# A change to a kernel

A Trainium2 kernel in Tile. Each change is traced through the code before it is run; then its result is given, and at the end why.

## The inputs

From the reference program:

~~~python
D_MODEL = 1024
BATCH = 1
SEQ = 1024
DEPTH = 1
HEAD_DIM = 64
A_GROUPS = 12
A_WIDTH = A_GROUPS * HEAD_DIM
A_CHUNK = 128
B_BLOCKS = 12
B_WIDTH = 768
B_BLOCK_DIM = B_WIDTH // B_BLOCKS
B_CONV = 4
RG_C = 8.0
C_HEADS = 12
C_WIDTH = C_HEADS * HEAD_DIM
C_CONFIGS = ((128, 1), (512, 4), (2048, 16))
ATT_BLOCK = 128
N_BUCKETS = 32
MAX_DISTANCE = 2048
N_BRANCH = 3
D_FF = 2816
FFN_CONV = 3
EPS = 1e-6
NEG_INF = -1e30
IN_COLS = 2 * A_WIDTH + 2 * B_WIDTH + 3 * C_WIDTH + N_BRANCH * D_MODEL
kernel_name = "hybrid_gated_parallel_mixers"
_first_inputs = setup_inputs
~~~

The reference program's inputs, by name, type and shape:

~~~text
x: float32 [1, 1024, 1024]
c: float32 [1, 1024]
w_ada: float32 [1, 1024, 6144]
b_ada: float32 [1, 6144]
norm1: float32 [1, 1024]
w_in: float32 [1, 1024, 8448]
a_ln: float32 [1, 768]
a_ws: float32 [1, 12, 128, 128]
a_bs: float32 [1, 12, 128]
b_conv_w: float32 [1, 4, 768]
b_conv_b: float32 [1, 768]
b_wa: float32 [1, 12, 64, 64]
b_ba: float32 [1, 768]
b_wx: float32 [1, 12, 64, 64]
b_bx: float32 [1, 768]
b_lam: float32 [1, 768]
rel_table: float32 [32, 12]
p_a: float32 [1, 768, 1024]
p_b: float32 [1, 768, 1024]
p_c: float32 [1, 768, 1024]
w_out: float32 [1, 1024, 1024]
norm2: float32 [1, 1024]
f_wgate: float32 [1, 1024, 2816]
f_wup: float32 [1, 1024, 2816]
f_conv_w: float32 [1, 3, 2816]
f_conv_b: float32 [1, 2816]
f_wdown: float32 [1, 2816, 1024]
final_norm: float32 [1024]
~~~

## The kernel

This version passes the check below. Parts that the changes do not touch are left out, as marked.

~~~python
import math
from contextlib import ExitStack
import numpy as np
import concourse.bass as bass
import concourse.tile as tile
from concourse import mybir
from concourse._compat import with_exitstack
from concourse.masks import make_identity
F32 = mybir.dt.float32
F32R = mybir.dt.float32r
BF16 = mybir.dt.bfloat16
AF = mybir.ActivationFunctionType
OP = mybir.AluOpType
PSUM = bass.MemoryType.PSUM
DRAM = bass.MemoryType.DRAM
P = 128
S = 1024
D = 1024
KD = D // P
NT = S // P
HALF = 512
W = 768
KW = W // P
NH = 12
# ... lines 25 to 27 left out
EPS = 1e-6
COL = dict(au=0, av=768, bx=1536, bg=2304, cq=3072, ck=3840, cv=4608, z=5376)
RW = 384
CSPLIT = 4
# ... lines 32 to 41 left out
def shape_constants():
# ... lines 43 to 46 left out
    add = np.zeros((2, RW), np.float32)
    for cfg, (ok, dil) in enumerate(((near, 1), (near | hop, 4))):
        bucket = _t5_bucket(np.maximum(delta, 0) * dil)
        onehot[bucket[ok], cfg, np.arange(RW)[ok]] = 1.0
        add[cfg] = np.where(ok, 0.0, BIG)
    add[1] += np.where(near & hop, -math.log(2.0), 0.0).astype(np.float32)
    return {"k_onehot": onehot, "k_add": np.ascontiguousarray(np.broadcast_to(add[None], (P, 2, RW)))}
def bcast_rows(ap, parts, n):
    return bass.AP(tensor=ap.tensor, offset=ap.offset, ap=[[0, parts], [1, n]])
@with_exitstack
def trunk(ctx: ExitStack, tc: tile.TileContext, I: dict, out: bass.AP, dbg=None):
    nc = tc.nc
    pe, act, dve, pool = nc.tensor, nc.scalar, nc.vector, nc.gpsimd
    for n in ("w_ada", "b_ada", "norm1", "w_in", "a_ln", "a_ws", "a_bs", "b_conv_w", "b_conv_b", "b_wa", "b_ba",
              "b_wx", "b_bx", "b_lam", "p_a", "p_b", "p_c", "w_out", "norm2", "f_wgate", "f_wup", "f_conv_w",
              "f_conv_b", "f_wdown", "x"):
        I[n] = I[n][0]
    x = I["x"]
    const = ctx.enter_context(tc.tile_pool(name="const", bufs=1))
    dram = ctx.enter_context(tc.tile_pool(name="dram", bufs=1, space=DRAM))
    ring = ctx.enter_context(tc.tile_pool(name="ring", bufs=1))
# ... lines 68 to 78 left out
    z_scr = {n: rows_scr(n, KW) for n in ("au", "bx", "bg")}
    qk_scr = {n: [dram.tile(sh, F32, name=f"{n}{h}_scr") for h in range(NH)]
              for n, sh in (("q", [2, 2, HD, S]), ("k", [2, HD, S]))}
    g_scr = rows_scr("g", 3 * KD)
    o_scr = {b: rows_scr(f"o{b}", KW) for b in "abc"}
    x2_scr = rows_scr("x2", NT)
    ff_scr = rows_scr("ff", KF)
    def rstd_of(ms, eps_, pl):
        t = pl.tile([P, 1], F32, name="rstd", tag="rstd", bufs=4)
        pool.tensor_scalar(t, ms, eps_, None, op0=OP.add)
        pool.tensor_tensor(t, t, mhalf[:, :1], op=OP.pow)
        return t
    def split_to(h, l, src, l_eng, h_eng=None):
        if h_eng is dve:
            dve.tensor_copy(h, src)
        else:
            act.activation(h, src, AF.Copy)
        l_eng.tensor_tensor(l, src, h.bitcast(F32), op=OP.subtract)
    def kview(w, c0, n, r0=0, r1=None):
        return w[r0:r1, c0:c0 + n].rearrange("(k p) c -> p k c", p=P)
    def raw_tile(view, shape):
        raw = ring.tile([P] + shape, F32, tag="raw", bufs=4, name="raw")
        nc.sync.dma_start(raw, view)
        return raw
    def ring_split(src, shape, l_eng):
        h = ring.tile([P] + shape, F32R, tag="wh", bufs=8, name="wh")
        l = ring.tile([P] + shape, F32R, tag="wl", bufs=8, name="wl")
        split_to(h, l, src, l_eng)
        return h, l
# ... lines 108 to 154 stand in the diff
            j = 0
            for k in range(4):
                th, tl = tcomb[tn][k]
                for a, b in ((wh, th), (wh, tl), (wl, th)):
# ... lines 159 to 165 stand in the diff
            pass
    def unit_ts(gb, tcomb, views, ot):
        raws = [raw_tile(v, [4, 256]) for v in views]
# ... lines 169 to 176 stand in the diff
                    banks[t2][bk] = gb()
                if outs[t2] is None:
                    outs[t2] = ot()
                for i in range(2):
                    t = 2 * t2 + i
                    sl = slice(t * P, t * P + P)
                    j = 0
                    for k in range(4):
                        th, tl = tcomb[tn][k]
                        wh, wl = wc[k // 2]
                        for a, b in ((th, wh), (th, wl), (tl, wh)):
                            pe.matmul(banks[t2][bk][:, 256 * i:256 * i + 256], a[:, sl], b[:, k % 2, :],
# ... lines 189 to 195 stand in the diff
    def gb1(bk=None):
        return pp.tile([P, HALF], F32, tag="g", bufs=6, name="g")
    def mb1():
# ... lines 199 to 227 stand in the diff
        pool.memset(rows, 0.0)
        r0 = 0
        for n_, ap in parts:
            nc.gpsimd.dma_start(rows[r0:r0 + ap.shape[0]], ap)
            at[n_] = r0
            r0 += ap.shape[0]
        return rows
    def vec(n_):
        return I[n_].rearrange("(k p) -> k p", p=P)
    def taps(n_):
        return I[n_].rearrange("j (k p) -> (j k) p", p=P)
    rows0 = row_block([("b_ada", vec("b_ada")), ("norm1", vec("norm1")), ("norm2", vec("norm2")),
                       ("b_conv_w", taps("b_conv_w")), ("b_conv_b", vec("b_conv_b")), ("b_ba", vec("b_ba")),
                       ("b_bx", vec("b_bx")), ("b_lam", vec("b_lam"))], "rows0")
    rows1 = row_block([("f_conv_w", taps("f_conv_w")), ("f_conv_b", vec("f_conv_b")), ("a_bs", I["a_bs"])], "rows1")
    act.activation(crow, crow, AF.Silu)
    pt = mb1()
    pe.transpose(pt[:, :8], crow, ident[:8, :8])
    cond = const.tile([P, 8], F32, name="cond")
    dve.tensor_copy(cond, pt[:, :8])
    cols = []
    for rows in (rows0, rows1):
        pt = mb1()
        pe.transpose(pt[:, :P], rows, ident)
        col = const.tile([P, P], F32, name=f"cols{len(cols)}")
        dve.tensor_copy(col, pt[:, :P])
        cols.append(col)
# ... lines 255 to 258 left out
    def ada_part(pl, third, q):
        acc = pl.tile([P, 256], F32, tag="adaa", bufs=1, name="adaa")
        col = third * D + 256 * q
        for kh in range(2):
            wt = raw_tile(kview(I["w_ada"], col, 256, 512 * kh, 512 * kh + 512), [4, 256])
            for i in range(4):
                k = 4 * kh + i
                if k == 0:
                    dve.tensor_scalar(acc, wt[:, i], cond[:, k:k + 1], None, op0=OP.mult)
                else:
                    dve.scalar_tensor_tensor(acc, wt[:, i], cond[:, k:k + 1], acc, op0=OP.mult, op1=OP.add)
        return acc
    def ada_cols(pl, dst, third, q):
        acc = ada_part(pl, third, q)
        pt = mb1()
        for j in range(2):
            pe.matmul(pt[:, j:j + 1], acc[:, j * P:(j + 1) * P], ones[:, 0:1], start=True, stop=True)
        dve.tensor_tensor(dst[:, 2 * q:2 * q + 2], pt[:, 0:2], c0("b_ada", 8 * third + 2 * q, 2), op=OP.add)
    def rms(xt, pl, junk):
        ms = pl.tile([P, 1], F32, tag="ms", bufs=4, name="ms")
        act.activation(junk, xt, AF.Square, scale=1.0 / math.sqrt(D), accum_out=ms)
        return rstd_of(ms, EPS, pl)
    mod1 = const.tile([P, 2, 8], F32, name="mod1")
    mod2 = const.tile([P, 2, 8], F32, name="mod2")
    def scale_cols(mod, norm, q):
        sl = slice(4 * q, 4 * q + 4)
        dve.scalar_tensor_tensor(mod[:, 0, sl], mod[:, 0, sl], 1.0, c0(norm, 4 * q, 4), op0=OP.add, op1=OP.mult)
    tcomb = {n: [None] * 4 for n in ("B11", "B21", "B22", "T1", "T2", "T3", "T4")}
    def block(tco, pl, name, kk, src, l_eng=pool, h_eng=None):
# ... lines 288 to 301 stand in the diff
        for k in range(1, KD):
            dve.scalar_tensor_tensor(acc, early[third, q, k], cond[:, k:k + 1], acc, op0=OP.mult, op1=OP.add)
        pt = mb1()
# ... lines 305 to 318 stand in the diff
            for i in range(4):
# ... lines 320 to 357 stand in the diff
                    post(m, j + i)
                    continue
                if post:
                    post(m)
                nc.scalar.dma_start(dst[j + i], m.rearrange("p a b -> p (a b)"))
            if between:
                between.pop(0)()
    def func(f, scale=1.0):
        return lambda m: act.activation(m, m, f, scale=scale)
    def project_rows(j):
        cc = [512 * j, 512 * j + 256]
        dsts = [(v_scr, COL["cv"], c, None) if c < W else (av_scr, COL["av"], c - W, AF.Gelu_apprx_tanh) for c in cc]
        views = [kview(I["w_in"], col + c, 256, 512 * kh, 512 * kh + 512)
                 for (_, col, c, _) in dsts for kh in range(2)]
        outs = unit_ts(gb1, tcomb, views, ot2)
        for t2 in range(2):
            for m, (dst, _, c, f) in zip(outs[t2], dsts):
                if f:
                    act.activation(m, m, f)
                for h in range(2):
                    r0 = h * HALF + 2 * t2 * P
                    nc.scalar.dma_start(dst[r0:r0 + 2 * P, c:c + 256].rearrange("(a p) c -> p a c", p=P),
                                        m[:, h].rearrange("p (a c) -> p a c", a=2))
    def bias_tables(pl):
        onehot = pl.tile([NB, 2, RW], F32, name="onehot")
        nc.gpsimd.dma_start(onehot, I["k_onehot"])
        rel = pl.tile([NB, NH], F32, name="rel")
        nc.gpsimd.dma_start(rel, I["rel_table"])
        relx = pl.tile([NB, NH, NB], F32, name="relx")
        dve.tensor_scalar(relx, rel[:, :, None].to_broadcast([NB, NH, NB]), -1.0, None, op0=OP.mult)
        for cfg in range(2):
            addt = pl.tile([P, RW], F32, tag="addt", bufs=2, name="addt")
            nc.gpsimd.dma_start(addt, I["k_add"][:, cfg, :])
            for g in range(3):
# ... lines 392 to 394 left out
                t = pl.tile([P, RW], F32, tag="btab", bufs=2, name="btab")
                dve.tensor_tensor(t, pt[:, :RW], addt, op=OP.add)
                nc.scalar.dma_start(b_scr[cfg * NH + 4 * g:cfg * NH + 4 * g + 4, :]
                                    .rearrange("h (i u) -> (h i) u", u=RW), t)
    def recurrence_consts(rg):
        lam = c0("b_lam", 0, KW)
        sp = rg.tile([P, KW], F32, name="sp")
# ... lines 402 to 405 left out
        dve.tensor_scalar(sp, zz, 0.0, None, op0=OP.max)
        dve.tensor_tensor(zz, zz, lam, op=OP.min)
        act.activation(zz, zz, AF.Exp)
        dve.tensor_scalar(w2, zz, 2.0, None, op0=OP.add)
# ... lines 410 to 412 left out
        dve.tensor_scalar(zz, w2, 2.0 / 19, 2.0 / 17, op0=OP.mult, op1=OP.add)
        for j in range(15, 0, -2):
            dve.tensor_tensor(zz, zz, w2, op=OP.mult)
            dve.tensor_scalar(zz, zz, 2.0 / j, None, op0=OP.add)
        dve.tensor_tensor(zz, zz, w_, op=OP.mult)
        dve.tensor_tensor(sp, sp, zz, op=OP.add)
        spp = rg.tile([P, KW], F32, name="spp")
        spn = rg.tile([P, KW], F32, name="spn")
        dve.tensor_scalar(spp, sp, 8.0, None, op0=OP.mult)
        dve.tensor_scalar(spn, sp, -8.0, None, op0=OP.mult)
        return spp, spn
    def recurrence(rg, ct, spp, spn):
# ... lines 425 to 429 left out
        nc.sync.dma_start(xp[:, 3:], z_scr["bx"][ct])
        bd = rg.tile([P, 2, P], F32, tag="bd", bufs=1, name="bd")
        pool.memset(bd, 0.0)
        for g, wn in enumerate(("b_wa", "b_wx")):
            for b in range(2):
                nc.sync.dma_start(bd[64 * b:64 * b + 64, g, 64 * b:64 * b + 64], I[wn][2 * ct + b])
        xv = rt("xv", "xv")[:, :S]
        dve.tensor_scalar(xv, xp[:, 3:], c0("b_conv_w", 3 * KW + ct), c0("b_conv_b", ct), op0=OP.mult, op1=OP.add)
        for j in range(3):
            dve.scalar_tensor_tensor(xv, xp[:, j:j + S], c0("b_conv_w", j * KW + ct), xv, op0=OP.mult, op1=OP.add)
        rr = rt("rr", "rr")[:, :S]
        ii = rt("ii", "ii")[:, :S]
        for g, (dst, bn) in enumerate(((rr, "b_ba"), (ii, "b_bx"))):
            for h in range(2):
                pt = mb1()
                pe.matmul(pt, bd[:, g, :], xv[:, HALF * h:HALF * h + HALF], start=True, stop=True)
                act.activation(dst[:, HALF * h:HALF * h + HALF], pt, AF.Sigmoid, bias=c0(bn, ct))
        aa = rt("xp", "aa")[:, :S]
        th = rt("th", "th")[:, :S]
        act.activation(aa, rr, AF.Exp, scale=spn[:, ct:ct + 1])
        act.activation(th, rr, AF.Tanh, scale=spp[:, ct:ct + 1])
        dve.tensor_tensor(rr, aa, aa, op=OP.mult)
        dve.scalar_tensor_tensor(th, rr, 1.0, th, op0=OP.add, op1=OP.mult)
# ... lines 453 to 457 left out
        dve.tensor_tensor_scan(hs, aa, xv, 0.0, op0=OP.mult, op1=OP.add)
        gg = rt("rr", "gg")[:, :S]
        nc.sync.dma_start(gg, z_scr["bg"][ct])
        dve.tensor_tensor(gg, gg, hs, op=OP.mult)
        nc.sync.dma_start(o_scr["b"][ct], gg)
    def spatial_gating(sg):
        stats = sg.tile([P, NT, 2], F32, name="stats")
        for t in range(NT):
            row = sg.tile([P, D], F32, tag="vs", bufs=1, name="row")[:, :W]
# ... lines 467 to 472 left out
            rs = rstd_of(mv[:, 1:2], EPS, sg)
            pool.tensor_copy(stats[:, t, 0:1], mv[:, 0:1])
            pool.tensor_copy(stats[:, t, 1:2], rs)
# ... lines 476 to 479 left out
        for ct in range(KW):
            rows = slice(ct * P, ct * P + P)
            wr = sg.tile([P, 2, P], F32, tag="wr", bufs=1, name="wr")
            nc.sync.dma_start(wr, I["a_ws"][2 * ct:2 * ct + 2].rearrange("g t s -> t g s"))
# ... lines 484 to 490 left out
            nc.sync.dma_start(lnb, bcast_rows(I["a_ln"][rows], P, P))
            vs = sg.tile([P, NT, P], F32, tag="vs", bufs=1, name="vs")
            nc.sync.dma_start(vs, av_scr[:, rows].rearrange("(t p) c -> p t c", p=P))
            for t in range(NT):
                dve.tensor_scalar(vs[:, t, :], vs[:, t, :], stats[:, t, 0:1], stats[:, t, 1:2], op0=OP.subtract,
                                  op1=OP.mult)
            dve.tensor_tensor(vs, vs, lnb[:, None, :].to_broadcast([P, NT, P]), op=OP.mult)
            uu = sg.tile([P, S], F32, tag="uu", bufs=1, name="uu")
            nc.sync.dma_start(uu, z_scr["au"][ct])
            sv = sg.tile([P, NT, P], F32, tag="sv", bufs=1, name="sv")
            for i in range(2):
                pt = mb1()
                pe.matmul(pt, wst[:, i, :], vs[:, :, HD * i:HD * i + HD], start=True, stop=True)
                act.activation(sv[:, :, HD * i:HD * i + HD], pt.rearrange("p (n c) -> p n c", c=HD), AF.Identity,
                               bias=c1("a_bs", 2 * ct + i))
            for h in range(2):
                pt = mb1()
                for n in range(4):
                    pe.transpose(pt[:, n * P:(n + 1) * P], sv[:, 4 * h + n, :], ident)
                sl = slice(HALF * h, HALF * h + HALF)
                dve.tensor_tensor(uu[:, sl], uu[:, sl], pt, op=OP.mult)
            nc.sync.dma_start(o_scr["a"][ct], uu)
    g_rows = {2: dram.tile([1, D], F32, name="g1_scr"), 5: dram.tile([1, D], F32, name="g2_scr")}
    def ada_row(pl, third, q, bank):
        row = pl.tile([1, 256], F32, tag="grow", bufs=1, name="grow")
        c = third * D + q * 256
        nc.sync.dma_start(row, I["b_ada"][c:c + 256].rearrange("(o n) -> o n", o=1))
        acc = ada_part(pl, third, q)
        pt = bank()
        pe.matmul(pt[0:1, :256], ones[:, 0:1], acc, start=True, stop=True)
        dve.tensor_tensor(row, row, pt[0:1, :256], op=OP.add)
# ... lines 522 to 528 stand in the diff
        recurrence(rg, 0, spp, spn)
        for j in range(3):
            project_rows(j)
            recurrence(rg, 1 + j, spp, spn)
        project(COL["au"], z_scr["au"], func(AF.Gelu_apprx_tanh))
        recurrence(rg, 4, spp, spn)
        recurrence(rg, 5, spp, spn)
    with tc.tile_pool(name="sg", bufs=1) as sg, tc.tile_pool(name="hl", bufs=1) as hlp:
        def store_heads(name, ix, j, t):
            for i in range(2):
                nc.scalar.dma_start(qk_scr[name][2 * j + i][ix], t[HD * i:HD * i + HD, :])
        def parts(m, scale, eng):
            mf = m.rearrange("p a b -> p (a b)")
            h = hlp.tile([P, S], F32R, tag="hl", bufs=2, name="hl")
            act.activation(h, mf, AF.Copy, scale=scale)
            h = h.bitcast(F32)
            if scale == 1.0:
                eng.tensor_tensor(mf.bitcast(F32R), mf, h, op=OP.subtract)
            else:
                eng.scalar_tensor_tensor(mf.bitcast(F32R), mf, scale, h, op0=OP.mult, op1=OP.subtract)
            return h, mf
        def post_q(m, j):
            for c, src in enumerate(parts(m, -0.125, dve)):
                store_heads("q", (1, c), j, src)
                dst = hlp.tile([P, S], F32, tag="hl", bufs=2, name="hlp")
                act.activation(dst.rearrange("p (t r i) -> p t r i", t=NT, r=4),
                               src.rearrange("p (t i r) -> p t r i", t=NT, r=4), AF.Copy)
                store_heads("q", (0, c), j, dst)
        def post_k(m, j):
            for c, src in enumerate(parts(m, 1.0, pool)):
                store_heads("k", (c,), j, src)
        project(COL["z"], g_scr, func(AF.Sigmoid), j1=4)
        spatial_gating(sg)
        project(COL["cq"], None, post_q)
        project(COL["ck"], None, post_k)
    hd_s = ctx.enter_context(ExitStack())
    hd = hd_s.enter_context(tc.tile_pool(name="hd", bufs=1))
    with tc.tile_pool(name="ad", bufs=1) as ad:
        def late(a):
            third, q = (4, 3, 2)[a // 4], a % 4
            if third == 2:
                ada_row(ad, 2, q, mb1)
            else:
                ada_cols(ad, mod2[:, 4 - third, :], third, q)
        project(COL["z"], g_scr, func(AF.Sigmoid), [lambda a=a: (late(a), late(a + 1)) for a in range(0, 12, 2)], 4, 16)
        for q in range(2):
            scale_cols(mod2, "norm2", q)
    def load_head(h):
        def tl():
            return hd.tile([P, 2, S], F32R, tag="qk", bufs=2, name="qk") if h % 2 == 0 else \
                wk.tile([P, 2, S], F32R, tag="ot", bufs=2, name="qk")
        qq, kk = tl(), tl()
        nc.gpsimd.dma_start(qq, qk_scr["q"][h].rearrange("a c b s -> (c b) a s"))
        for i in range(2):
            nc.gpsimd.dma_start(kk[HD * i:HD * i + HD], qk_scr["k"][h].rearrange("c b s -> b c s"))
        qp, qn, kh, kl = qq[:, 0], qq[:, 1], kk[:, 0], kk[:, 1]
        bt = hd.tile([P, 2, 256], F32, tag="bt", bufs=2, name="bt")
        for cfg in range(2):
            row = b_scr[cfg * NH + h:cfg * NH + h + 1, :]
            for q in range(4):
                if cfg == 0:
                    src = bass.AP(tensor=row.tensor, offset=row.offset + 127 - q, ap=[[RW - 4, 32], [1, 256]])
                else:
                    src = bass.AP(tensor=row.tensor, offset=row.offset + 127 - 32 * q, ap=[[RW - 1, 32], [1, 256]])
                nc.sync.dma_start(bt[32 * q:32 * q + 32, cfg, :], src)
        return qp, qn, kh, kl, bt
    project(COL["z"], g_scr, func(AF.Sigmoid), (), 16, 20)
    head0 = load_head(0)
    project(COL["z"], g_scr, func(AF.Sigmoid), (), 20, 3 * KD)
    x1.close()
    ps1.close()
    ps2 = ctx.enter_context(ExitStack())
    pq = ps2.enter_context(tc.tile_pool(name="ps2", bufs=1, space=PSUM))
    ps2a = ctx.enter_context(ExitStack())
    pqa = ps2a.enter_context(tc.tile_pool(name="ps2a", bufs=1, space=PSUM, side="right"))
    def gbank(name="g"):
        return pq.tile([P, HALF], F32, tag="g", bufs=2, name=name)
    def tbank(name="t"):
        return pq.tile([P, HALF], F32, tag="t", bufs=2, name=name)
    def sbank(name="s"):
        return pqa.tile([P, HALF], F32, tag="s", bufs=2, name=name)
    def obank(name="o"):
        return pqa.tile([P, HALF], F32, tag="o", bufs=2, name=name)
    mp_s = ctx.enter_context(ExitStack())
    mrg = [mp_s.enter_context(tc.tile_pool(name=f"mrg{h}", bufs=1, side="right")) for h in range(2)]
    mp = mp_s.enter_context(tc.tile_pool(name="mp", bufs=1, side="right"))
    merged = [mp.tile([P, S], F32, tag="m", bufs=8, name="m") for _ in range(KD)]
    def oT(h):
        return mrg[h].tile([P, HALF], F32R, tag="oT", bufs=2 * KW, name="oT")
    def load_branch(b, h, ks):
        res = {}
        for k in ks:
            hh, ll = oT(h), oT(h)
            raw = ll.bitcast(F32)
            nc.sync.dma_start(raw, o_scr[b][k][:, HALF * h:HALF * h + HALF])
# ... lines 624 to 626 left out
    MORDER = [(0, 0), (1, 0), (0, 1), (1, 1)] + [(c, h) for c in range(2, 6) for h in range(2)] \
        + [(6, 0), (7, 0), (6, 1), (7, 1)]
    def merge(b, zi, emit, xs, then=None, k0=0, k1=KW, chunk=6):
# ... lines 630 to 632 left out
        def load(co):
            gate = raw_tile(g_scr[zi * KD + co], [S])
# ... lines 635 to 638 left out
        order = [(0, 0), (0, 1), (1, 0), (1, 1)] * (b == "a") + MORDER[4 * (b == "a"):]
        for at_, (co, h) in enumerate(order):
# ... lines 641 to 643 left out
            gate, ws = loaded[co]
# ... lines 645 to 647 left out
            for k in range(n):
                wh, wl = ws[k // g]
                xh, xl = xs[k0 + k, h]
# ... lines 651 to 662 left out
        dve.tensor_tensor(gate, pt, gate, op=OP.mult)
        pool.tensor_tensor(merged[co][:, sl], merged[co][:, sl], gate, op=OP.add)
    def load_values(ap, hp):
        rows = slice(P * hp, P * hp + P)
        v1 = ap.tile([P, NT, P], F32, tag="v1", bufs=2, name="v1")
# ... lines 668 to 674 left out
    def head_steps(ap, h, pairs):
# ... lines 676 to 684 left out
        def logits(s_):
# ... lines 686 to 705 left out
            for cfg, idx, of, n in todo:
                dve.tensor_tensor_reduce(out=pm[:, of:of + n], in0=sb[:, of:of + n], in1=bt[:, cfg, 256 - n:],
                                         scale=1.0, scalar=3e38, op0=OP.add, op1=OP.min,
                                         accum_out=stt[:, cfg, 0, idx:idx + 1])
                act.activation(pm[:, of:of + n], pm[:, of:of + n], AF.Exp, scale=-1.0,
                               bias=stt[:, cfg, 0, idx:idx + 1], accum_out=stt[:, cfg, 1, idx:idx + 1])
# ... lines 712 to 781 left out
        for s_ in range(7):
            yield h + DQ * s_, lambda s_=s_: logits(s_)
        yield h + DQ * 6 + 0.02, factors
        for s_ in range(7):
# ... lines 786 to 799 left out
    with tc.tile_pool(name="att", bufs=1) as ap, tc.manual_schedule(engines={mybir.EngineType.PE}):
        pairs, xlast = {}, {}
        fill = filler()
        steps = [(t, 1, f) for h in range(NH) for t, f in head_steps(ap, h, pairs)]
# ... lines 804 to 806 left out
        for _, _, f in sorted(steps, key=lambda x_: x_[:2]):
            f()
        for _ in fill:
# ... lines 810 to 819 left out
        raw = raw_tile(kview(I["p_c"], 256 * q, 256, CSPLIT * P, W), [KW - CSPLIT, 256])
# ... lines 821 to 824 left out
    for h in range(2):
        for co in range(KD):
            sl = slice(HALF * h, HALF * h + HALF)
# ... lines 828 to 830 left out
            for k in range(KW - CSPLIT):
                wh, wl = pc[co // 2]
                xh, xl = xlast[CSPLIT + k, h]
                for a_, b_ in ((wh, xh), (wh, xl), (wl, xh)):
# ... lines 835 to 837 left out
            tmp = ring_tmp([HALF])
            dve.tensor_tensor(tmp, pt, ml.bitcast(F32), op=OP.mult)
            dve.tensor_tensor(tmp, merged[co][:, sl], tmp, op=OP.add)
            split_to(mh, ml, tmp, pool)
    mp_s.close()
    xc2p = x2s.enter_context(tc.tile_pool(name="xc2", bufs=1, side="right"))
    xc2 = {n: xc2m for n in mtag}
    xc2.update({n: xc2p for n in ("B11", "B21", "T1")})
    with tc.tile_pool(name="xh", bufs=1, side="right") as xh_:
        gl_s = ctx.enter_context(ExitStack())
        gl = gl_s.enter_context(tc.tile_pool(name="gl", bufs=1))
        g1b = gl.tile([P, D], F32, name="g1b")
        nc.sync.dma_start(g1b, bcast_rows(g_rows[2], P, D))
        tcomb2 = {n: [None] * 4 for n in ("B11", "B21", "B22", "T1", "T2", "T3", "T4")}
        xlow = [None] * KD
        for h in range(2):
            x2 = [gl.tile([P, D], F32, tag="x2", bufs=4, name="x2") for _ in range(4)]
            for i in range(4):
                nc.scalar.dma_start(x2[i], x[(4 * h + i) * P:(4 * h + i + 1) * P, :])
            for c in range(4):
                cs = slice(256 * c, 256 * c + 256)
                ws = []
                for kh in range(2):
                    raw = raw_tile(kview(I["w_out"], 256 * c, 256, 512 * kh, 512 * kh + 512), [4, 256])
                    ws += [ring_split(raw[:, 2 * p:2 * p + 2, :], [2, 256], (dve, pool)[p]) for p in range(2)]
                for i in range(4):
                    pt = gbank("go")
                    j = 0
                    for k in range(KD):
                        wh, wl = ws[k // 2]
                        mh, ml = mhl[k][h]
                        sl = slice(i * P, i * P + P)
                        for a_, b_ in ((mh, wh), (mh, wl), (ml, wh)):
                            pe.matmul(pt[:, :256], a_[:, sl], b_[:, k % 2, :], start=(j == 0), stop=(j == 3 * KD - 1))
                            j += 1
                    tmp = ring_tmp([256])
                    dve.tensor_tensor(tmp, pt[:, :256], g1b[:, cs], op=OP.mult)
                    dve.tensor_tensor(x2[i][:, cs], x2[i][:, cs], tmp, op=OP.add)
            for i in range(4):
                t = 4 * h + i
                nc.scalar.dma_start(x2_scr[t], x2[i])
                rs = rms(x2[i], gl, gl.tile([P, D], BF16, tag="junk", bufs=1, name="junk"))
                dve.tensor_scalar(x2[i], x2[i], rs, None, op0=OP.mult)
            def mod_t(k, dst):
# ... lines 882 to 884 left out
                if k % 2:
                    act.activation(dst, pt, AF.Identity, scale=mod2[:, 0, k:k + 1], bias=mod2[:, 1, k:k + 1])
                else:
                    dve.tensor_scalar(dst, pt, mod2[:, 0, k:k + 1], mod2[:, 1, k:k + 1], op0=OP.mult, op1=OP.add)
            if h == 0:
                for k in range(KD):
                    xlow[k] = xslot(xc2, "B22" if k >= 4 else "T4", F32, "xlow")
                    mod_t(k, xlow[k])
                    block(tcomb2, xc2, "B21" if k >= 4 else "B11", k % 4, xlow[k])
            else:
                b12, b22 = [[xh_.tile([P, HALF], F32, tag="xhi", bufs=8, name="xhi") for _ in range(4)]
                            for _ in range(2)]
                t1 = [xslot(xc2, "T3", F32, "t1") for _ in range(4)]
                t2 = [xslot(xc2, "B22", F32, "t2") for _ in range(4)]
                sub = lambda o_, a_, b_: dve.tensor_tensor(o_, a_, b_, op=OP.subtract)
                for kk in range(4):
                    mod_t(kk, b12[kk])
                    mod_t(kk + 4, b22[kk])
                    sub(t1[kk], b12[kk], xlow[kk])
                    block(tcomb2, xc2, "T1", kk, t1[kk], (dve, pool)[kk % 2])
                    sub(t2[kk], b22[kk], t1[kk])
                for kk in range(4):
                    block(tcomb2, xc2, "T2", kk, t2[kk], (dve, pool)[kk % 2])
                    sub(b12[kk], b22[kk], b12[kk])
                for kk in range(4):
                    block(tcomb2, xc2, "T3", kk, b12[kk], (dve, pool)[kk % 2])
                    sub(t2[kk], t2[kk], xlow[kk + 4])
                for n, src in (("T4", t2), ("B22", b22)):
                    for kk in range(4):
                        block(tcomb2, xc2, n, kk, src[kk], pool)
        gl_s.close()
    ps2.close()
    ps3 = ctx.enter_context(ExitStack())
    p3 = {bk: ps3.enter_context(tc.tile_pool(name=f"ps3{bk}", bufs=1, space=PSUM, side=side))
          for bk, side in (("x", "right"), ("z", "left"))}
    def gb3(bk="z"):
        pl = "x" if bk in "xy" else "z"
        return p3[pl].tile([P, HALF], F32, tag="g", bufs=4, name="g3")
    g2p = ctx.enter_context(tc.tile_pool(name="g2p", bufs=1))
    g2b = g2p.tile([P, D], F32, name="g2b")
    with tc.tile_pool(name="ff", bufs=1) as ff:
        for f0 in range(0, KF, 2):
            gp = [ff.tile([P, S + 2], F32, tag="gp", bufs=3, name="gp") for _ in range(2)]
# ... lines 928 to 936 stand in the diff
                    next(unit)
                    next(unit)
            run(gate)
            ys = []
            for i in range(2):
                y = ff.tile([P, S], F32, tag="y", bufs=2, name="y")
                ft = f0 + i
                dve.tensor_scalar(y, gp[i][:, 2:], c1("f_conv_w", 2 * KF + ft), c1("f_conv_b", ft), op0=OP.mult,
                                  op1=OP.add)
                for j in range(2):
                    dve.scalar_tensor_tensor(y, gp[i][:, j:j + S], c1("f_conv_w", j * KF + ft), y, op0=OP.mult,
                                             op1=OP.add)
                act.activation(y, y, AF.Gelu_apprx_tanh)
                ys.append(y)
            run(upper)
            for i in range(2):
                uf = up[i].rearrange("p a b -> p (a b)")
                dve.tensor_tensor(uf, uf, ys[i], op=OP.mult)
                nc.scalar.dma_start(ff_scr[f0 + i], uf)
            if f0 < 8:
                ada_row(ff, 5, f0 // 2, gb3)
        nc.sync.dma_start(g2b, bcast_rows(g_rows[5], P, D))
    ps3.close()
    p4 = ctx.enter_context(tc.tile_pool(name="ps4", bufs=1, space=PSUM))
    dn = ctx.enter_context(tc.tile_pool(name="dn", bufs=1))
    accs = [dn.tile([P, D], F32, tag="acc", bufs=NT, name="acc") for _ in range(NT)]
    lo, hi = slice(0, HALF), slice(HALF, D)
# ... lines 964 to 966 left out
    def dn_load(f, n):
        fr, wr = [[None, None] for _ in range(n)], [[None, None] for _ in range(n)]
        for half, s_ in enumerate((lo, hi)):
            for i in range(n):
                r = xslot(xc2, ("B11", "B21")[half], F32, "fr")
                nc.sync.dma_start(r, ff_scr[f + i][:, s_])
                fr[i][half] = r
                w = xslot(xc2, ("T1", "T2")[half], F32, "wr")
                nc.sync.dma_start(w, I["f_wdown"][(f + i) * P:(f + i + 1) * P, s_])
                (dve, pool)[i % 2].tensor_tensor(w, w, g2b[:, s_], op=OP.mult)
                wr[i][half] = w
        return fr, wr
    def t_split(src, l_eng):
        h, l = xslot(xc2, "T3", name="th"), xslot(xc2, "T4", name="tl")
        split_to(h, l, src, l_eng)
        return h, l
    def tblocks(fr):
        b = []
        for kk in range(2):
            b.append((fr[kk][0], fr[kk][1], fr[kk + 2][0], fr[kk + 2][1]))
        yield "B11", [t_split(x_[0], pool) for x_ in b]
        yield "B21", [t_split(x_[2], pool) for x_ in b]
        def tmp():
            return xslot(xc2, "B22", F32, "tt")
        t1 = [tmp() for _ in b]
        for t, x_ in zip(t1, b):
            dve.tensor_tensor(t, x_[1], x_[0], op=OP.subtract)
        yield "T1", [t_split(t, pool) for t in t1]
        t2 = [tmp() for _ in b]
        for t, u, x_ in zip(t2, t1, b):
            dve.tensor_tensor(t, x_[3], u, op=OP.subtract)
        yield "T2", [t_split(t, pool) for t in t2]
        yield "B22", [t_split(x_[3], pool) for x_ in b]
        t3 = [tmp() for _ in b]
        for t, x_ in zip(t3, b):
            dve.tensor_tensor(t, x_[3], x_[1], op=OP.subtract)
        yield "T3", [t_split(t, pool) for t in t3]
        t4 = [tmp() for _ in b]
        for t, u, x_ in zip(t4, t2, b):
            dve.tensor_tensor(t, x_[2], u, op=OP.subtract)
        yield "T4n", [t_split(t, pool) for t in t4]
    def wblocks(wr):
        b = []
        for kk in range(2):
            b.append((wr[kk][0], wr[kk + 2][0], wr[kk][1], wr[kk + 2][1]))
        sp = lambda s, e: ring_split(s, [HALF], e)
        yield [sp(x_[0], pool) for x_ in b]
        yield [sp(x_[1], pool) for x_ in b]
        def tmp():
            return ring.tile([P, HALF], F32, tag="raw", bufs=4, name="wt")
        s1 = [tmp() for _ in b]
        for t, x_ in zip(s1, b):
            pool.tensor_tensor(t, x_[2], x_[3], op=OP.add)
        yield [sp(t, dve) for t in s1]
        s2 = [tmp() for _ in b]
        for t, u, x_ in zip(s2, s1, b):
            pool.tensor_tensor(t, u, x_[0], op=OP.subtract)
        yield [sp(t, dve) for t in s2]
        s4 = [tmp() for _ in b]
        for t, u, x_ in zip(s4, s2, b):
            dve.tensor_tensor(t, x_[1], u, op=OP.subtract)
        yield [sp(t, dve) for t in s4]
        s3 = [tmp() for _ in b]
        for t, x_ in zip(s3, b):
            pool.tensor_tensor(t, x_[0], x_[2], op=OP.subtract)
        yield [sp(t, dve) for t in s3]
        yield [sp(x_[3], dve) for x_ in b]
    STEPS = (("x", 0, lo), ("y", 0, lo), ("z", 4, hi), ("x", 4, lo), ("z", 4, lo), ("x", 4, hi), ("x", 0, hi))
    def xb():
        return p4.tile([P, HALF], F32, tag="x", bufs=4, name="xb")
    def zb():
        return p4.tile([P, HALF], F32, tag="z", bufs=4, name="zb")
    CH = KF // 4
    for ch in range(CH):
# ... lines 1041 to 1043 left out
        banks = {}
        for (tn, ts_), ws, (bk, dt, dsl) in zip(tblocks(fr), wblocks(wr), STEPS):
# ... lines 1046 to 1061 left out
    fnb = ring.tile([P, D], F32, tag="raw", bufs=4, name="fnb")
    nc.sync.dma_start(fnb, bcast_rows(I["final_norm"], P, D))
    for t in range(NT):
        for dh, dsl in enumerate((lo, hi)):
# ... lines 1066 to 1068 left out
            for f_, w_ in zip(fs, wl_):
                th, tl = f_[t // 4]
                wh, wl = w_[dh]
# ... lines 1072 to 1077 left out
        rs = rms(accs[t], dn, xc2p.tile([P, D], BF16, tag="T1", bufs=8, name="junk"))
# ... lines 1079 to 1098 left out
~~~

## The check

Each version is built for the chip and then run in the instruction-level simulator with its race detector on. The run must end, and the outputs must be finite and agree with the reference within bounds. A version can fail by a data race, a semaphore race, a deadlock, NaN or inf, wrong values, a read of memory that it has not written, or a refusal by the build. The simulator fills memory that was never written with NaN and refuses most reads of bytes that still belong to an earlier tile. Tile gives a tile its slot at its first write; tiles of one tag take their slots in the order in which the code first writes them, while other ready work may be reordered; a deadlock over slots is found when the kernel is built.

## Change 1, to the kernel above

~~~diff
--- before.py
+++ after.py
@@ -108,47 +108,44 @@
     def ring_tmp(shape):
         return ring.tile([P] + shape, F32, tag="st", bufs=3, name="st")
     def weight_combos(a11, a12, a21, a22, shape, engs=(pool, dve, pool, dve), l_engs=(dve, pool)):
+        src = {"A11": a11, "A12": a12, "A22": a22}
+        formed = {"S1": (a21, OP.add, a22), "S2": ("S1", OP.subtract, a11), "S3": (a11, OP.subtract, a21),
+                  "S4": (a12, OP.subtract, "S2")}
         j = [0]
-        def sp(src):
+        def get(name):
+            if name not in src:
+                x_, op, y_ = formed[name]
+                s_ = src[name] = ring_tmp(shape)
+                engs[int(name[1]) - 1].tensor_tensor(s_, src.get(x_) if isinstance(x_, str) else x_,
+                                                     src.get(y_) if isinstance(y_, str) else y_, op=op)
             j[0] += 1
-            return ring_split(src, shape, l_engs[j[0] % len(l_engs)])
-        yield "A11", sp(a11)
-        yield "A12", sp(a12)
-        s1 = ring_tmp(shape)
-        engs[0].tensor_tensor(s1, a21, a22, op=OP.add)
-        yield "S1", sp(s1)
-        s2 = ring_tmp(shape)
-        engs[1].tensor_tensor(s2, s1, a11, op=OP.subtract)
-        yield "S2", sp(s2)
-        s3 = ring_tmp(shape)
-        engs[2].tensor_tensor(s3, a11, a21, op=OP.subtract)
-        yield "S3", sp(s3)
-        yield "A22", sp(a22)
-        s4 = ring_tmp(shape)
-        engs[3].tensor_tensor(s4, a12, s2, op=OP.subtract)
-        yield "S4", sp(s4)
+            return ring_split(src[name], shape, l_engs[j[0] % len(l_engs)])
+        return get
     ORDER = (("A11", "B11", "x"), ("A12", "B21", "y"), ("S1", "T1", "z"), ("S2", "T2", "x"), ("S3", "T3", "x"),
              ("A22", "T4", "w"), ("S4", "B22", "z"))
-    def unit_evac(step, banks, m0, m1):
-        if step == 0:
+    EARLY_ORDER = (ORDER[0], ORDER[2], ORDER[1]) + ORDER[3:]
+    def unit_evac(wn, banks, m0, m1):
+        if wn == "A11":
             act.activation(m0[0], banks["x"], AF.Copy)
-        elif step == 1:
+        elif wn == "A12":
             dve.tensor_tensor(m0[0], banks["y"], m0[0], op=OP.add)
-        elif step == 3:
+        elif wn == "S2":
             act.activation(m0[1], banks["x"], AF.Copy)
-        elif step == 4:
+        elif wn == "S3":
             act.activation(m1[0], banks["x"], AF.Copy)
             dve.tensor_tensor(m1[1], banks["z"], m1[0], op=OP.add)
-        elif step == 5:
+        elif wn == "A22":
             dve.tensor_tensor(m1[0], m1[0], banks["w"], op=OP.subtract)
-        elif step == 6:
+        elif wn == "S4":
             dve.tensor_tensor(m0[1], banks["z"], m0[1], op=OP.add)
-    def unit_ws(gb, tcomb, v0, v1, m0, m1):
-        r0 = raw_tile(v0, [KD, P])
-        r1 = raw_tile(v1, [KD, P])
+    def unit_raw(v0, v1):
+        return raw_tile(v0, [KD, P]), raw_tile(v1, [KD, P])
+    def unit_ws(gb, tcomb, raws, m0, m1, order=ORDER):
+        r0, r1 = raws
         banks = {}
-        wc = weight_combos(r0[:, :4, :], r0[:, 4:, :], r1[:, :4, :], r1[:, 4:, :], [4, P])
-        for step, ((wn, (wh, wl)), (_, tn, bk)) in enumerate(zip(wc, ORDER)):
+        get = weight_combos(r0[:, :4, :], r0[:, 4:, :], r1[:, :4, :], r1[:, 4:, :], [4, P])
+        for wn, tn, bk in order:
+            wh, wl = get(wn)
             fresh = bk not in banks
             if fresh:
                 banks[bk] = gb(bk)
@@ -159,7 +156,7 @@
                     pe.matmul(banks[bk], a[:, k, :], b, start=(fresh and j == 0), stop=(j == 11),
                               skip_group_check=True)
                     j += 1
-            unit_evac(step, banks, m0, m1)
+            unit_evac(wn, banks, m0, m1)
             yield
     def run(unit):
         for _ in unit:
@@ -169,8 +166,8 @@
         parts = [weight_combos(*[r[:, 2 * p:2 * p + 2, :] for r in raws], [2, 256]) for p in range(2)]
         banks = [{}, {}]
         outs = [None, None]
-        for step, (_, tn, bk) in enumerate(ORDER):
-            wc = [next(g)[1] for g in parts]
+        for wn, tn, bk in ORDER:
+            wc = [g(wn) for g in parts]
             for t2 in range(2):
                 fresh = bk not in banks[t2]
                 if fresh:
@@ -189,7 +186,7 @@
                                       start=(fresh and i == 0 and j == 0), stop=(j == 11), skip_group_check=True)
                             j += 1
                 m0, m1 = outs[t2]
-                unit_evac(step, banks[t2], (m0[:, 0], m0[:, 1]), (m1[:, 0], m1[:, 1]))
+                unit_evac(wn, banks[t2], (m0[:, 0], m0[:, 1]), (m1[:, 0], m1[:, 1]))
         return outs
     ps1 = ctx.enter_context(ExitStack())
     pp = ps1.enter_context(tc.tile_pool(name="ps1", bufs=1, space=PSUM))
@@ -199,29 +196,37 @@
         return pp.tile([P, HALF], F32, tag="m", bufs=2, name="m")
     x1 = ctx.enter_context(ExitStack())
     xc = {n: x1.enter_context(tc.tile_pool(name=f"xc1{n}", bufs=1, side="right"))
-          for n in ("B11", "B21", "T1", "B22", "T4", "T3", "T2")}
+          for n in ("B11", "B21", "T1", "B22", "T4", "T3")}
+    wk_s = ctx.enter_context(ExitStack())
+    wk = wk_s.enter_context(tc.tile_pool(name="wk", bufs=1))
+    def ot2():
+        t = wk.tile([P, 2, 2, HALF], F32, tag="ot", bufs=2, name="ot")
+        return t[:, 0], t[:, 1]
     def xslot(pl, tag, dt=F32R, name="xs"):
         return (pl[tag] if isinstance(pl, dict) else pl).tile([P, HALF], dt, tag=tag, bufs=8, name=name)
     st = ctx.enter_context(ExitStack())
     init = st.enter_context(tc.tile_pool(name="init", bufs=1))
     crow = init.tile([8, P], F32, name="crow")
     nc.scalar.dma_start(crow, I["c"].rearrange("o (k p) -> (o k) p", p=P))
+    xh_s = ctx.enter_context(ExitStack())
+    xh = xh_s.enter_context(tc.tile_pool(name="xh", bufs=1, side="right"))
     early = {}
-    xr = {}
-    for q, third, tag in ((0, 1, "T2"), (0, 0, "T3"), (1, 1, "B22"), (1, 0, "T1")):
-        if tag == "B22":
-            xr = {(k, 0): xslot(xc, "T4", F32, "xr") for k in range(KD)}
-        if True:
+    def load_early(q):
+        for third, tag in ((1, "T3"), (0, "B22")):
             for k in range(KD):
                 w = xslot(xc, tag, F32, "adaw")
                 c = third * D + q * HALF
                 nc.sync.dma_start(w, I["w_ada"][k * P:(k + 1) * P, c:c + HALF])
                 early[third, q, k] = w
+    load_early(0)
     xts = []
     for t in range(NT):
-        xt = init.tile([P, D], F32, tag="xt", bufs=8, name="xt")
+        xt = (init if t < 4 else xh).tile([P, D], F32, tag="xt", bufs=4, name="xt")
         nc.sync.dma_start(xt, x[t * P:(t + 1) * P, :])
         xts.append(xt)
+    first = [unit_raw(kview(I["w_in"], COL["bx"] + j * P, P), kview(I["w_in"], COL["bx"] + (j + 1) * P, P))
+             for j in (0, 2)]
+    load_early(1)
     at = {}
     def row_block(parts, name):
         rows = init.tile([P, P], F32, name=name)
@@ -288,14 +293,6 @@
         h, l = xslot(pl, name), xslot(pl, name)
         split_to(h, l, src, l_eng, h_eng)
         tco[name][kk] = (h, l)
-    def token_combos(tco, pl, kk, b11, b12, b21, b22, steps=("T1", "T2", "T3", "T4"), eng=None):
-        e = eng or dve
-        t1, t2, t3, t4 = [ring_tmp([HALF]) for _ in range(4)]
-        e.tensor_tensor(t1, b12, b11, op=OP.subtract)
-        e.tensor_tensor(t2, b22, t1, op=OP.subtract)
-        e.tensor_tensor(t3, b22, b12, op=OP.subtract)
-        e.tensor_tensor(t4, t2, b21, op=OP.subtract)
-        return dict(T1=t1, T2=t2, T3=t3, T4=t4)
     def early_cols(dst, third, q):
         acc = ring_tmp([HALF])
         dve.tensor_scalar(acc, early[third, q, 0], cond[:, 0:1], None, op0=OP.mult)
@@ -305,14 +302,21 @@
         for j in range(4):
             pe.matmul(pt[:, j:j + 1], acc[:, j * P:(j + 1) * P], ones[:, 0:1], start=True, stop=True)
         dve.tensor_tensor(dst[:, 4 * q:4 * q + 4], pt[:, 0:4], c0("b_ada", 8 * third + 4 * q, 4), op=OP.add)
-    for q in range(2):
+    def early_mod(q):
         early_cols(mod1[:, 0, :], 1, q)
         early_cols(mod1[:, 1, :], 0, q)
         scale_cols(mod1, "norm1", q)
+    def modulate(eng, dst, src, k):
+        if eng is act:
+            act.activation(dst, src, AF.Identity, scale=mod1[:, 0, k:k + 1], bias=mod1[:, 1, k:k + 1])
+        else:
+            eng.tensor_scalar(dst, src, mod1[:, 0, k:k + 1], mod1[:, 1, k:k + 1], op0=OP.mult, op1=OP.add)
+    early_mod(0)
+    xr = {(k, 0): xslot(xc, "T4", F32, "xr") for k in range(KD)}
     for h in range(2):
         for i in range(4):
             t = 4 * h + i
-            rs = rms(xts[t], init, init.tile([P, D], BF16, tag="junk", bufs=2, name="junk"))
+            rs = rms(xts[t], init, init.tile([P, D], BF16, tag="junk", bufs=1, name="junk"))
             dve.tensor_scalar(xts[t], xts[t], rs, None, op0=OP.mult)
         for k in range(KD):
             pt = gb1()
@@ -320,38 +324,64 @@
                 pe.transpose(pt[:, i * P:(i + 1) * P], xts[4 * h + i][:, k * P:(k + 1) * P], ident)
             if h:
                 if k % 2 == 0:
-                    pair = init.tile([P, 2, HALF], F32, tag="xt", bufs=8, name="xr1")
+                    pair = init.tile([P, 2, HALF], F32, tag="xt", bufs=4, name="xr1")
                 xr[k, h] = pair[:, k % 2]
-            if k % 2 and h:
-                act.activation(xr[k, h], pt, AF.Identity, scale=mod1[:, 0, k:k + 1], bias=mod1[:, 1, k:k + 1])
+            if k >= 4:
+                act.activation(xr[k, h], pt, AF.Copy)
+                continue
+            modulate(act if k % 2 else dve, xr[k, h], pt, k)
+            if h == 0:
+                block(tcomb, xc, "B11", k, xr[k, 0], (dve, pool)[k % 2])
             else:
-                dve.tensor_scalar(xr[k, h], pt, mod1[:, 0, k:k + 1], mod1[:, 1, k:k + 1], op0=OP.mult, op1=OP.add)
-            if h == 0:
-                block(tcomb, xc, "B21" if k >= 4 else "B11", k % 4, xr[k, 0], (dve, pool)[k % 2])
+                t1 = ring_tmp([HALF])
+                dve.tensor_tensor(t1, xr[k, 1], xr[k, 0], op=OP.subtract)
+                block(tcomb, xc, "T1", k, t1, (dve, pool)[k % 2])
+    xh_s.close()
+    xc["T2"] = x1.enter_context(tc.tile_pool(name="xc1T2", bufs=1, side="right"))
+    ms_ = [ot2(), ot2()]
+    units = [unit_ws(gb1, tcomb, r, (m0[:, 0], m0[:, 1]), (m1[:, 0], m1[:, 1]), EARLY_ORDER)
+             for r, (m0, m1) in zip(first, ms_)]
+    for _ in range(2):
+        for u in units:
+            next(u)
+    early_mod(1)
+    b11, b12 = [[xr[k, h] for k in range(4)] for h in range(2)]
+    b21, b22 = [[xr[k, h] for k in range(4, KD)] for h in range(2)]
     for kk in range(4):
-        b11, b12, b21, b22 = xr[kk, 0], xr[kk, 1], xr[kk + 4, 0], xr[kk + 4, 1]
-        t1 = ring_tmp([HALF])
-        dve.tensor_tensor(t1, b12, b11, op=OP.subtract)
-        block(tcomb, xc, "T1", kk, t1, (pool, dve)[kk % 2])
-        block(tcomb, xc, "B22", kk, b22, pool)
-        dve.tensor_tensor(b12, b22, b12, op=OP.subtract)
-        dve.tensor_tensor(b22, b12, b11, op=OP.add)
-        block(tcomb, xc, "T2", kk, b22, dve)
-        t4 = ring_tmp([HALF])
-        dve.tensor_tensor(t4, b22, b21, op=OP.subtract)
-        block(tcomb, xc, "T3", kk, b12, dve, dve)
-        block(tcomb, xc, "T4", kk, t4, pool)
+        modulate(dve, b21[kk], b21[kk], kk + 4)
+        block(tcomb, xc, "B21", kk, b21[kk], (pool, dve)[kk % 2])
+    for u in units:
+        next(u)
+    for kk in range(4):
+        modulate(act if kk % 2 else dve, b22[kk], b22[kk], kk + 4)
+        dve.tensor_tensor(b12[kk], b22[kk], b12[kk], op=OP.subtract)
+        t2 = ring_tmp([HALF])
+        dve.tensor_tensor(t2, b12[kk], b11[kk], op=OP.add)
+        block(tcomb, xc, "T2", kk, t2, (pool, dve)[kk % 2])
+        dve.tensor_tensor(b21[kk], t2, b21[kk], op=OP.subtract)
+    for u in units:
+        next(u)
+    for kk in range(4):
+        block(tcomb, xc, "T3", kk, b12[kk], (pool, dve)[kk % 2])
+    for u in units:
+        next(u)
+    for kk in range(4):
+        block(tcomb, xc, "T4", kk, b21[kk], (pool, dve)[kk % 2])
+    for u in units:
+        next(u)
+    for kk in range(4):
+        block(tcomb, xc, "B22", kk, b22[kk], (pool, dve)[kk % 2])
+    for u in units:
+        run(u)
     st.close()
-    wk_s = ctx.enter_context(ExitStack())
-    wk = wk_s.enter_context(tc.tile_pool(name="wk", bufs=1))
-    def ot2():
-        t = wk.tile([P, 2, 2, HALF], F32, tag="ot", bufs=2, name="ot")
-        return t[:, 0], t[:, 1]
+    for j, mm in enumerate(ms_):
+        for i, m in enumerate(mm):
+            nc.scalar.dma_start(z_scr["bx"][2 * j + i], m.rearrange("p a b -> p (a b)"))
     def project(col, dst, post, between=(), j0=0, j1=KW):
         between = list(between)
         for j in range(j0, j1, 2):
             m0, m1 = ot2()
-            run(unit_ws(gb1, tcomb, kview(I["w_in"], col + j * P, P), kview(I["w_in"], col + (j + 1) * P, P),
+            run(unit_ws(gb1, tcomb, unit_raw(kview(I["w_in"], col + j * P, P), kview(I["w_in"], col + (j + 1) * P, P)),
                         (m0[:, 0], m0[:, 1]), (m1[:, 0], m1[:, 1])))
             for i, m in enumerate((m0, m1)):
                 if dst is None:
@@ -522,7 +552,7 @@
         nc.sync.dma_start(g_rows[third][:, q * 256:q * 256 + 256], row)
     with tc.tile_pool(name="bt", bufs=1) as btp:
         bias_tables(btp)
-        project(COL["bx"], z_scr["bx"], None)
+        project(COL["bx"], z_scr["bx"], None, (), 4)
     project(COL["bg"], z_scr["bg"], func(AF.Gelu_apprx_tanh))
     with tc.tile_pool(name="rg", bufs=1) as rg:
         spp, spn = recurrence_consts(rg)
@@ -928,9 +958,9 @@
             for g in gp:
                 pool.memset(g[:, :2], 0.0)
             up = [ff.tile([P, 2, HALF], F32, tag="up", bufs=3, name="up") for _ in range(2)]
-            gate = unit_ws(gb3, tcomb2, kview(I["f_wgate"], f0 * P, P), kview(I["f_wgate"], (f0 + 1) * P, P),
+            gate = unit_ws(gb3, tcomb2, unit_raw(kview(I["f_wgate"], f0 * P, P), kview(I["f_wgate"], (f0 + 1) * P, P)),
                            *[(g[:, 2:2 + HALF], g[:, 2 + HALF:]) for g in gp])
-            upper = unit_ws(gb3, tcomb2, kview(I["f_wup"], f0 * P, P), kview(I["f_wup"], (f0 + 1) * P, P),
+            upper = unit_ws(gb3, tcomb2, unit_raw(kview(I["f_wup"], f0 * P, P), kview(I["f_wup"], (f0 + 1) * P, P)),
                             *[(u[:, 0], u[:, 1]) for u in up])
             if f0 == 0:
                 for unit in (gate, upper):
~~~

### Trace

**Step 1. The hunks in the diff's order.**
- `weight_combos`: a generator becomes a closure `get(name)`; S1 to S4 come lazily from `ring_tmp` (tag "st", 3 slots), splits from "wh"/"wl".
- `EARLY_ORDER`, `unit_evac`: steps are keyed by weight name; the new order is A11, S1, A12, S2, S3, A22, S4.
- `unit_raw`, `unit_ws`: raw tiles (tag "raw", 4 slots) are loaded by the caller; `unit_ts` follows.
- Pools: "T2" is opened later; `wk` and `ot2` move up; a right-side pool `xh` holds four of the "xt" tiles; init keeps four.
- `load_early`: the early w_ada tiles go to tags "T3" and "B22", twice each.
- `token_combos` is removed; `early_mod`, `modulate` are added; the `xr` tiles for h = 0 are in tag "T4".
- The token blocks are interleaved with two running units; stores to `z_scr["bx"]`; `project` starts from j0 = 4; the FFN call sites use `unit_raw`.

**Step 2. Names and order in `get`.**
`"S2": ("S1", OP.subtract, a11)` needs S1 in `src`. In ORDER and in EARLY_ORDER S1 comes before S2, and S2 before S4, so `src.get` finds both. A tile passed as `a21` is not a string and goes through unchanged. Operator and operands match the removed lines: a21+a22, S1−a11, a11−a21, a12−S2. `engs[int(name[1]) - 1]` gives indices 0 to 3, as before. This place holds.

**Step 3. Evacuation under EARLY_ORDER.**
Bank x: A11 starts it, S2 and S3 add to it. Bank z: S1 starts it, S4 adds. Do the evacuations still meet their inputs? A11 copies x into `m0[0]`; A12 adds y to that; S3 reads z after S1 alone, as in the old order. S1 has no evacuation. Moving A12 behind S1 touches neither z nor x. The arithmetic is unchanged.

**Step 4. PSUM tag "g", 6 slots, two units.**
After two rounds the units hold x and z each, 4 slots. A12 adds y for each, 6 in all, and y is free after its evacuation. `early_mod(1)` takes its bank from `mb1`, another tag. At S3 each x ends; w for A22 then takes a free slot. The count never passes 6.

**Step 5. Tag "st", 3 slots.**
After two rounds S1 of both units is live (S2 reads it): 2 slots. `early_cols` takes the third for `acc` and releases it, twice. `t2` takes the third, four times, each released after the split and the subtraction into `b21`. S2 of unit 0 takes the third and frees S1 of unit 0; S2 of unit 1 takes that one. Two S2 tiles stay to S4; S3 takes the third in turn, then S4. With slots from a free pool, three suffice.

**Step 6. Tag "raw".**
`first` writes four raw tiles, all 4 slots. Until the units end no printed code of that stretch writes another "raw" tile; `load_early` uses "T3" and "B22". No starvation here.

**Step 7. Tags "T3" and "B22".**
`load_early(0)` fills 8 and 8. `load_early(1)` wants the same 16, which `early_mod(0)` releases; that depends on `cond` and `cols`, whose loads are on the scalar and gpsimd queues, so the sync queue waiting on these releases does not block them. The q = 1 tiles are read by `early_mod(1)`, before the T3 block and the B22 block. T3's sources are `b12` and B22's are `b22`, both halves of `pair` tiles in init, not in these tags. These two tags close.

**Step 8. Tag "xt" and the pools.**
x tiles 0 to 3 sit in init, 4 to 7 in `xh`. The h = 1 loop creates 4 `pair` tiles in init, after the h = 0 transposes have read tiles 0 to 3: 4 slots, enough. `xh` is on top of the right side when it closes; the T2 pool then follows. Space shifts by equal 16 KiB amounts: T2 replaces `xh`, `wk` replaces half of "xt", so the sum grows little.

**Step 9. Tag "T4", 8 slots.**
`xr = {(k, 0): xslot(xc, "T4", F32, "xr") for k in range(KD)}` gives 8 tiles in 8 slots. `b11` is k = 0..3, `b21` is k = 4..7. Who frees them before `block(tcomb, xc, "T4", kk, b21[kk], ...)`?

`b11[kk]` is last read by `tensor_tensor(t2, b12[kk], b11[kk])`. After the T2 loop these 4 slots are free. But `tensor_tensor(b21[kk], t2, b21[kk], op=OP.subtract)` puts the T4 combination in place, so the 4 `b21` tiles stay live and are themselves the sources of the T4 blocks. The removed code had put it in `t4 = ring_tmp([HALF])`, which released both `xr` tiles of that kk first.

`block` takes `h, l = xslot(pl, name), xslot(pl, name)`, and `split_to` writes h from src, then l from src and h. Those h and l tiles stay in `tcomb` for every later unit. By hand, free slots:
- kk = 0: 4 − 2 = 2, then `b21[0]` is released: 3.
- kk = 1: 3 − 2 = 1, release: 2.
- kk = 2: 2 − 2 = 0, release: 1.
- kk = 3: h takes the last, 0 free. l needs a slot. The eight are 7 h/l tiles and `b21[3]`.

**Step 10. Can `b21[3]` go earlier?**
Its accessors include `l_eng.tensor_tensor(l, src, h.bitcast(F32), op=OP.subtract)` with src = `b21[3]`. That instruction writes l, so its slot must exist first, and the slot is released only after that same instruction. None of the 7 other tiles can be released either: the T4 matmuls of A22 and of every later `project` read them. The instruction waits on itself, on every schedule. The Trainium skill does not say how such a cycle is reported; the stated slot rule puts it at the build.

**Step 11. Remaining places.**
The `z_scr["bx"]` stores write rows 0 to 3 and `project(..., 4)` does 4 and 5: all six are covered. The FFN calls issue four raw loads for gate and upper before the units run, 4 slots, as before in demand.

**Step 12. Weighing.**
The one fault found is the T4 tag, one slot short at kk = 3, and it does not depend on timing. It would be met while slots are being assigned, before any value is computed. A deadlock is forecast.

Verdict before the run: it deadlocks (chance of passing: 4 in 100).

### Result

The version deadlocked.

~~~text
DeadlockException: Deadlock detected!
Tile xs_884 (needed by I-886, InstTensorTensor from kernel.py::96) is waiting for a slot of tag 'T4' of pool 'xc1T4' (bufs=8); all of that tag's slots are held by xr_377, xs_871, xs_872, xs_875, xs_876, xs_879, xs_880, xs_883.
Tile raw_1447 (needed by I-1448, InstDMACopy from kernel.py::101) is waiting for a slot of tag 'raw' (without tag= or offset=, a tile's tag is its name) of pool 'ring' (bufs=4); all of that tag's slots are held by raw_1167, raw_1169, raw_1307, raw_1309.
Tile ot_1027 (needed by I-1049, InstActivation from kernel.py::129) is waiting for a slot of tag 'ot' (without tag= or offset=, a tile's tag is its name) of pool 'wk' (bufs=2); all of that tag's slots are held by ot_578, ot_579.
Tile st_1283 (needed by I-1284, InstTensorTensor from kernel.py::119) is waiting for a slot of tag 'st' (without tag= or offset=, a tile's tag is its name) of pool 'ring' (bufs=3); all of that tag's slots are held by st_1207, st_1226, st_1245.
Tile wh_1209 (needed by I-1211, InstActivation from kernel.py::95) is waiting for a slot of tag 'wh' (without tag= or offset=, a tile's tag is its name) of pool 'ring' (bufs=8); all of that tag's slots are held by wh_1089, wh_1108, wh_1126, wh_1146, wh_1171, wh_1189, wh_887, wh_905.
Tile g_1175 (needed by I-1176, InstMatmult from kernel.py::156) is waiting for a slot of tag 'g' (without tag= or offset=, a tile's tag is its name) of pool 'ps1' (bufs=6); all of that tag's slots are held by g_1036, g_1054, g_1074, g_1130, g_891, g_909.
Tile bd_2613 (needed by I-2614, InstMemset from kernel.py::462) is waiting for a slot of tag 'bd' (without tag= or offset=, a tile's tag is its name) of pool 'rg' (bufs=1); all of that tag's slots are held by bd_2119.
If the tiles on a line above must be live at the same time, raise bufs= for their tag or give some of them another tag.
  line 1125, in kernel: with tile.TileContext(nc, schedule_with_timeline_sim=True) as tc:
~~~

## Trying a fix

Steps 9 and 10 found this fault. The message shows it: xs_884, the last `l` of "T4", waits while xr_377, which is `b21[3]`, and seven xs tiles hold all 8 slots. The repair moves that source into `b12`, whose T3 use has ended.

~~~diff
--- before.py
+++ after.py
@@ -364,8 +364,9 @@
     for kk in range(4):
         block(tcomb, xc, "T3", kk, b12[kk], (pool, dve)[kk % 2])
+        dve.tensor_copy(b12[kk], b21[kk])
     for u in units:
         next(u)
     for kk in range(4):
-        block(tcomb, xc, "T4", kk, b21[kk], (pool, dve)[kk % 2])
+        block(tcomb, xc, "T4", kk, b12[kk], (pool, dve)[kk % 2])
     for u in units:
         next(u)
~~~

After the copies no source of a T4 block lies in tag "T4": its eight old tiles can all leave before the eight new ones are needed. The copy waits only for the T3 split of `b12[kk]` and keeps the fp32 value. No tile or space is added. The other lines of the message name later tiles that follow from the stalled T4 matmuls. A fault in values or races hidden behind the deadlock remains possible. Chance of passing: 80 in 100.

The patched version passed the check.

The pass confirms that freeing the "T4" sources removes the deadlock and that none hid behind it; it was not run on a chip. The patch cures the fault for the check, at the price of four `tensor_copy` and of T4 splits that follow the T3 splits. The forecast's "waits only for the T3 split" is false: the copy also waits for the subtraction that writes `b21[kk]`. No other place to mend shows.

## Why change 1 failed

The rule that decides the case is given with the check: a tile gets its slot at its first write. A slot whose last reader is the instruction making that first write can never serve it. Before the change the T4 combination went to `t4 = ring_tmp([HALF])`, so its source lay under another tag and both `xr` tiles of each kk could leave before the T4 block.

On a chip. The build stops while the instructions are being ordered, so no program exists and nothing reaches a chip.

The trace in hindsight. Steps 9 and 10 decided it, and the passing run bears them out. Step 11's "4 slots, as before in demand" holds for the peak: at f0 = 0 both units were advanced before either ended, so 4 raw tiles were live in the old code too. Past f0 = 0 only the order in the code is new: `unit_ws` formerly loaded its own 2 raw tiles when first advanced, and now `unit_raw` writes 4 ahead of `run(gate)`. The tag's 4 slots cover it. Step 8 is false where it says that "the sum grows little": over the stretch in which init is open the 16 KiB moves cancel, and the sum falls by 2 KiB, because "junk" goes from 2 slots to 1. The other counts recompute: "g" peaks at 6, "st" at 3, the space moves are 16 KiB each. The first result shows other tags waiting too; they were downstream of T4, since the patched version keeps their depths and passes.

To carry over. When an edit leaves a source, computed in place or not, under the tag that also receives the block's outputs, count free slots per trip to the last one: the source holds its slot until its last reader has run, so every output which that reader writes needs a slot besides it.
